# Encoder layer with bidirectional delta-rule heads, biased attention heads, final norm

A Trainium2 kernel in Tile, and a series of changes to it. Each change is traced through the code, then its result is given.

The kernel scales 2048 features of 768 tokens by the input gain and projects them with TensorE matmuls on hi/lo `F32R` splits; the row norm `rB` is applied when each of these projections leaves its PSUM tiles. For eight delta heads the generator `side` transposes k, q and v, builds decay matrices, inverts triangular blocks with DRAM bounces, and then scans four chains that carry a state `S`. Eight attention heads follow, each with a biased softmax over a group of four and a group of two token tiles. `run` emits a projection and calls `advance` after each quarter of it, so generator steps are interleaved with projection matmuls in code order. Dependencies follow that code order, tags with fixed slot counts decide where a tile lives, and the gated head outputs pass through `mixD` to the output projection, the residual add and the final norm.

## The inputs

The reference program's inputs, by name, type and shape:

~~~text
x_prompt: float32 [1, 512, 2048]
x_sample: float32 [1, 256, 2048]
norm_in_gain: float32 [1, 2048]
w_in: float32 [1, 2048, 8224]
conv_w: float32 [1, 5, 3072]
a_log: float32 [1, 2, 8]
dt_bias: float32 [1, 2, 8]
delta_norm_gain: float32 [1, 128]
w_out: float32 [1, 2048, 2048]
final_norm_gain: float32 [2048]
~~~

## The kernel

This version passes the check below.

~~~python
import numpy as np
import concourse.bass as bass
import concourse.tile as tile
from concourse import mybir
F32 = mybir.dt.float32
F32R = mybir.dt.float32r
AF = mybir.ActivationFunctionType
ALU = mybir.AluOpType
AX = mybir.AxisListType
PSUM = bass.MemoryType.PSUM
WPRI = 1500
WBUF = (2, 4)
SUB = lambda nc: nc.vector
P = 128
D = 2048
NK = 16
T = 768
TP, TS = 512, 256
NT = T // P
HALF = T // 2
NH = 8
EPS = 1e-6
DK_SCALE = 128.0 ** -0.5
C_ID, C_GT, C_LT, C_LE, C_GE, C_ONE, C_NF, C_NB = [i * P for i in range(8)]
def constants():
    m = np.arange(P)[:, None]
    i = np.arange(P)[None, :]
    f = np.float32
    neg = f(-1e30)
    return np.concatenate([
        (m == i), (m > i), (m < i), (m <= i), (m >= i), np.ones((P, P)),
        np.where(i < m, neg, 0), np.where(i > m, neg, 0),
    ], axis=1).astype(f)
def bias_tables():
    delta = np.arange(896)[None, :] - 384 - np.arange(P)[:, None]
    a = np.abs(delta)
    cnt = sum(((a % d == 0) & (a <= 64 * d)).astype(np.int64) for d in (1, 4, 16))
    lncnt = np.where(cnt > 0, np.log(np.maximum(cnt, 1)), -1e30)
    return np.stack([lncnt - 2.0 ** -(h + 1) * a for h in range(NH)]).astype(np.float32)
MARK=[]
def MK(label,i):
    MARK.append((label,getattr(i,"name",None) or i.ins.name))
    return i
def encoder_kernel(tc, xT, wt, wab, wo, convw, gain, dngain, fgain, alog, dtb, cst, tabs, yT, dbg=None):
    nc = tc.nc
    V, A, G, PE, SY = nc.vector, nc.scalar, nc.gpsimd, nc.tensor, nc.sync
    dbg = dbg or {}
    mixD = tc.dram_tile([NK, P, T], F32, name="mixD")
    with (
        tc.tile_pool(name="cp", bufs=1) as cp,
        tc.tile_pool(name="xp", bufs=1) as xp,
        tc.tile_pool(name="wp", bufs=1) as wp,
        tc.tile_pool(name="pm", bufs=4, space=PSUM) as pm,
        tc.tile_pool(name="pd", bufs=4, space=PSUM) as pd,
    ):
        def side_ps(name):
            return pd.tile([P, 512], F32, tag="sd", name=name)
        def const(c, n, name, dt=F32):
            t = cp.tile([P, n], F32, name=name)
            SY.dma_start(t, cst[:, c:c + n])
            return t
        g_in = cp.tile([P, NK], F32, name="g_in")
        SY.dma_start(g_in, gain)
        def wsplit(src, name):
            with tc.high_priority(offset=WPRI):
                ws = wp.tile([P, 512], F32, tag="wst", name="st" + name, bufs=WBUF[0])
                SY.dma_start(ws, src)
                r = []
                for j in (0, 1):
                    c = slice(256 * j, 256 * j + 256)
                    hi = wp.tile([P, 256], F32R, tag="whi", name=f"hi{name}{j}", bufs=WBUF[1])
                    A.copy(hi, ws[:, c])
                    lo = wp.tile([P, 256], F32R, tag="wlo", name=f"lo{name}{j}", bufs=WBUF[1])
                    V.tensor_tensor(out=lo, in0=ws[:, c], in1=hi.bitcast(F32), op=ALU.subtract)
                    r.append((hi, lo))
            return r
        xh, xl = [None] * NK, [None] * NK
        def xtiles(k, what):
            xh[k] = xp.tile([P, T], F32R, tag=f"xh{k}", name=f"xh_{what}{k}")
            xl[k] = xp.tile([P, T], F32R, tag=f"xl{k}", name=f"xl_{what}{k}")
        def kstep(ps, hi, lo, c0, m, k, first, last):
            for h in (0, 1):
                PE.matmul(ps[h][:m, :HALF], hi[:, c0:c0 + m], xh[k][:, h * HALF:(h + 1) * HALF], start=first, stop=False)
            for h in (0, 1):
                PE.matmul(ps[h][:m, :HALF], hi[:, c0:c0 + m], xl[k][:, h * HALF:(h + 1) * HALF], start=False, stop=False)
            for h in (0, 1):
                PE.matmul(ps[h][:m, :HALF], lo[:, c0:c0 + m], xh[k][:, h * HALF:(h + 1) * HALF], start=False, stop=last)
        def acc_pair(name):
            return [pm.tile([P, 512], F32, tag="mm", name=f"mm{name}_{h}") for h in (0, 1)]
        rB = cp.tile([P, T], F32, name="rB")
        eps_t = cp.tile([P, 1], F32, name="eps_t")
        V.memset(eps_t, EPS)
        def rms_rows(acc, out, ones):
            for h in (0, 1):
                s = slice(h * HALF, (h + 1) * HALF)
                pr = side_ps(f"rms{h}")
                PE.matmul(pr[:, :HALF], ones, acc[:, s], start=True, stop=True)
                A.activation(out[:, s], pr[:, :HALF], AF.Ln, bias=eps_t, scale=1.0 / D)
            A.activation(out, out, AF.Exp, scale=-0.5)
        with tc.tile_pool(name="sp", bufs=1) as sp:
            KB = 256
            TAGS = dict(f768=(3 * KB, 2), kq=(6 * KB, 2), AT=(6 * KB, 1), intra=(6 * KB, 2), XT=(6 * KB, 1), DN=(896, 1),
                        PB=(4 * KB, 1), PBT=(4 * KB, 1), dec=(2 * KB, 1), ktok=(3 * KB, 2), vtok=(3 * KB, 2),
                        oacc=(3 * KB, 1), cacc=(T + 4, 1), tmp=(256, 1), T3=(384, 1))
            def st(tag, shape, name, dt=F32):
                n, bufs = TAGS[tag]
                t = sp.tile([P, n], dt, tag=tag, name=name, bufs=bufs)
                w = int(np.prod(shape))
                v = t[:, :w]
                if len(shape) == 2:
                    v = v.rearrange("p (a b) -> p a b", a=shape[0])
                elif len(shape) == 3:
                    v = v.rearrange("p (a b c) -> p a b c", a=shape[0], b=shape[1])
                return v
            def f768(name):
                return st("f768", (T,), name)
            ps_k0 = acc_pair("k0")
            ps_ab = [side_ps("ab0"), side_ps("ab1")]
            xacc = f768("xacc")
            spots = ("AT", "intra", "XT", "kq", "kq", "oacc", "ktok", "vtok")
            hab = None
            for k in range(NK):
                xst = st(spots[k % 8], (T,), f"xst{k}")
                SY.dma_start(xst, xT[k])
                if k == 0:
                    wst = st("dec", (512,), "wab")
                    SY.dma_start(wst, wab)
                    hab = [st("PB", (512,), "habh", F32R), st("PBT", (512,), "habl", F32R)]
                    A.copy(hab[0], wst)
                    V.tensor_tensor(out=hab[1], in0=wst, in1=hab[0].bitcast(F32), op=ALU.subtract)
                if k % 4 == 0:
                    hk = wsplit(wt[40][:, k * P:(k + 4) * P], f"k0_{k}")
                xtiles(k, "x")
                A.mul(xh[k], xst, g_in[:, k:k + 1])
                V.scalar_tensor_tensor(out=xl[k], in0=xst, scalar=g_in[:, k:k + 1], in1=xh[k].bitcast(F32),
                                       op0=ALU.mult, op1=ALU.subtract)
                if k == 0:
                    A.activation(xacc, xst, AF.Square)
                else:
                    A.activation(xst, xst, AF.Square)
                    G.tensor_tensor(out=xacc, in0=xacc, in1=xst, op=ALU.add)
                kstep(ps_k0, *hk[k % 4 // 2], (k % 2) * P, P, k, k == 0, k == NK - 1)
                kstep(ps_ab, *hab, k * 32, 32, k, k == 0, k == NK - 1)
            ident = const(C_ID, P, "ident")
            mgl = st("oacc", (2, P), "mgl")
            SY.dma_start(mgl, cst[:, C_GT:C_GT + 2 * P].rearrange("p (a b) -> p a b", a=2))
            m_gt, m_lt = mgl[:, 0], mgl[:, 1]
            m_le = const(C_LE, P, "m_le")
            m_ge = const(C_GE, P, "m_ge")
            ones = const(C_ONE, P, "ones")
            cw = cp.tile([P, 24, 5], F32, name="cw")
            SY.dma_start(cw, convw)
            dng = cp.tile([P, 1], F32, name="dng")
            SY.dma_start(dng, dngain)
            L_r, id_r = [], None
            for nm, m in (("gt", m_gt), ("lt", m_lt)):
                t = cp.tile([P, P], F32R, name="r_" + nm)
                A.copy(t, m)
                L_r.append(t)
            id_r = cp.tile([P, P], F32R, name="id_r")
            A.copy(id_r, ident)
            negm = cp.tile([P, 2, P], F32R, name="negm")
            ngst = f768("ngst")
            SY.dma_start(ngst[:, :2 * P], cst[:, C_NF:C_NF + 2 * P])
            A.copy(negm, ngst[:, :2 * P].rearrange("p (d i) -> p d i", d=2))
            m_in = (m_le, m_ge)
            rms_rows(xacc, rB, ones)
            SH = [P, 2, NT, NH]
            def gt(name, dt=F32, shape=SH):
                return cp.tile(shape, dt, name=name)
            scr = st("AT", (6, 2 * NT * NH), "scr")
            def gtmp(j):
                return scr[:, j].rearrange("p (d t h) -> p d t h", d=2, t=NT)
            abs_ = f768("abs_")
            for h in (0, 1):
                s = slice(h * HALF, (h + 1) * HALF)
                V.tensor_tensor(out=abs_[:32, s], in0=ps_ab[h][:32, :HALF], in1=rB[:32, s], op=ALU.mult)
            pg = side_ps("pg")
            for t in range(NT):
                PE.transpose(pg[:, t * 32:(t + 1) * 32], abs_[:32, t * P:(t + 1) * P], ident[:32, :32])
            raw = scr[:, 4:6].rearrange("p b (d t h) -> p b d t h", d=2, t=NT)
            for ba in (0, 1):
                A.copy(raw[:, ba], pg[:, :NT * 32].rearrange("p (t b d h) -> p b d t h", t=NT, b=2, d=2)[:, ba])
            beta, egc, negegc, eglm, egl = gt("beta"), gt("egc"), gt("negegc"), gt("eglm"), gt("egl")
            w1, w2, w3, w4 = (gtmp(j) for j in range(4))
            fl = lambda t: t.rearrange("p d t h -> p (d t h)")
            A.activation(w1, raw[:, 0], AF.Exp, scale=-1.0)
            V.tensor_scalar(out=w1, in0=w1, scalar1=1.0, scalar2=None, op0=ALU.add)
            V.reciprocal(beta, w1)
            db16 = cp.tile([P, 2, NH], F32, name="db16")
            SY.dma_start(db16.rearrange("p d h -> p (d h)"), dtb.partition_broadcast(P))
            al16 = cp.tile([P, 2, NH], F32, name="al16")
            SY.dma_start(al16.rearrange("p d h -> p (d h)"), alog.partition_broadcast(P))
            xa = w2
            bc = lambda t: t.unsqueeze(2).to_broadcast(SH)
            V.tensor_tensor(out=xa, in0=raw[:, 1], in1=bc(db16), op=ALU.add)
            V.scalar_tensor_tensor(out=fl(w1), in0=fl(xa), scalar=-1.0, in1=fl(xa), op0=ALU.mult, op1=ALU.max)
            A.activation(w1, w1, AF.Exp, scale=-1.0)
            V.tensor_scalar(out=w3, in0=w1, scalar1=2.0, scalar2=None, op0=ALU.add)
            V.reciprocal(w3, w3)
            V.tensor_tensor(out=w1, in0=w1, in1=w3, op=ALU.mult)
            V.tensor_tensor(out=w3, in0=w1, in1=w1, op=ALU.mult)
            V.tensor_scalar(out=w4, in0=w3, scalar1=1.0 / 17, scalar2=None, op0=ALU.mult)
            for n in (15, 13, 11, 9, 7, 5, 3):
                V.scalar_tensor_tensor(out=fl(w4), in0=fl(w4), scalar=1.0 / n, in1=fl(w3), op0=ALU.add, op1=ALU.mult)
            V.scalar_tensor_tensor(out=fl(w4), in0=fl(w4), scalar=1.0, in1=fl(w1), op0=ALU.add, op1=ALU.mult)
            V.tensor_scalar(out=w4, in0=w4, scalar1=2.0, scalar2=None, op0=ALU.mult)
            V.scalar_tensor_tensor(out=fl(w2), in0=fl(xa), scalar=0.0, in1=fl(w4), op0=ALU.max, op1=ALU.add)
            A.activation(al16, al16, AF.Exp)
            V.tensor_scalar(out=al16, in0=al16, scalar1=-1.0, scalar2=None, op0=ALU.mult)
            gg = gt("gg")
            V.tensor_tensor(out=gg, in0=w2, in1=bc(al16), op=ALU.mult)
            ghi, glo = gt("ghi", F32R), gt("glo", F32R)
            A.copy(ghi, gg)
            V.tensor_tensor(out=glo, in0=gg, in1=ghi.bitcast(F32), op=ALU.subtract)
            pg2 = side_ps("pg2")
            nd = NT * NH
            for d in (0, 1):
                rhs = gg[:, d].rearrange("p t h -> p (t h)")
                for j, lhs in enumerate(((m_le, m_ge)[d], (m_gt, m_lt)[d], ones)):
                    o = j * 2 * nd + d * nd
                    PE.matmul(pg2[:, o:o + nd], lhs, rhs, start=True, stop=True)
            for j, t in enumerate((egc, eglm, egl)):
                A.activation(fl(t), pg2[:, j * 2 * nd:(j + 1) * 2 * nd], AF.Exp)
            V.tensor_scalar(out=negegc, in0=egc, scalar1=-1.0, scalar2=None, op0=ALU.mult)
            expo = cp.tile([P, 2 * NT], F32, name="expo")
            V.memset(expo[:, :NT], 0.5)
            V.memset(expo[:, NT:], -0.5)
            if "gate" in dbg:
                for j, t in enumerate((gg, beta, egc, eglm, egl)):
                    SY.dma_start(dbg["gate"][j], fl(t))
            cins = []
            for i in (0,):
                c = cp.tile([P, T + 8], F32, name=f"cin{i}")
                V.memset(c[:, 0:2], 0.0)
                V.memset(c[:, 514:518], 0.0)
                V.memset(c[:, 774:776], 0.0)
                cins.append(c)
            def project(f, post):
                ps = acc_pair(f"f{f}")
                for q in range(4):
                    hl = wsplit(wt[f][:, q * 512:(q + 1) * 512], f"f{f}_{q}")
                    for kk in range(4):
                        k = q * 4 + kk
                        kstep(ps, *hl[kk // 2], (kk % 2) * P, P, k, k == 0, k == NK - 1)
                    if q == 3:
                        post(ps)
                    yield
            n_cin = [0]
            def conv_silu(ps, ctile, dst_p, dst_s):
                cin = cins[0]
                n_cin[0] += 1
                V.tensor_tensor(out=cin[:, 2:386], in0=ps[0][:, :384], in1=rB[:, :384], op=ALU.mult)
                V.tensor_tensor(out=cin[:, 386:514], in0=ps[1][:, :128], in1=rB[:, 384:512], op=ALU.mult)
                V.tensor_tensor(out=cin[:, 518:774], in0=ps[1][:, 128:384], in1=rB[:, 512:768], op=ALU.mult)
                acc = st("cacc", (T + 4,), f"cacc{ctile}")
                w = T + 4
                V.tensor_scalar(out=acc, in0=cin[:, 0:w], scalar1=cw[:, ctile, 0:1], scalar2=None, op0=ALU.mult)
                for j in range(1, 5):
                    V.scalar_tensor_tensor(out=acc, in0=cin[:, j:j + w], scalar=cw[:, ctile, j:j + 1], in1=acc,
                                           op0=ALU.mult, op1=ALU.add)
                A.activation(dst_p, acc[:, :TP].rearrange("p (t i) -> p t i", i=P), AF.Silu)
                A.activation(dst_s, acc[:, TP + 4:].rearrange("p (t i) -> p t i", i=P), AF.Silu)
            def normed(ps, dst, scale=None):
                for h in (0, 1):
                    s = slice(h * HALF, (h + 1) * HALF)
                    if scale is None:
                        V.tensor_tensor(out=dst[:, s], in0=ps[h][:, :HALF], in1=rB[:, s], op=ALU.mult)
                    else:
                        V.scalar_tensor_tensor(out=dst[:, s], in0=ps[h][:, :HALF], scalar=scale, in1=rB[:, s],
                                               op0=ALU.mult, op1=ALU.mult)
            gates = {}
            def gate_post(key):
                def post(ps):
                    g = f768("gate" + key)
                    normed(ps, g)
                    A.activation(g, g, AF.Silu)
                    gates[key] = g
                return post
            tiles6 = ((0, 4), (4, 6))
            def delta_phase():
                dp = sp
                PB = st("PB", (32, 32), "PB")
                PBT = st("PBT", (32, 32), "PBT")
                G.memset(PB, 0.0)
                G.memset(PBT, 0.0)
                XT = st("XT", (2, NT, P), "XT")
                G.memset(XT, 0.0)
                DN = st("DN", (2, NT, 64), "DN")
                G.memset(DN, 0.0)
                DA = [tc.dram_tile([2, 4, NT, 32, 32], F32, name=f"DA{i}") for i in (0, 1)]
                DX = [tc.dram_tile([2, 4, NT, 32, 32], F32, name=f"DX{i}") for i in (0, 1)]
                DD = [tc.dram_tile([2, 4, NT, 32, 32], F32, name=f"DD{i}") for i in (0, 1)]
                kqs, vts = {}, {}
                def q_post(h, slot):
                    def post(ps):
                        if h not in kqs:
                            kqs[h] = st("kq", (NT, 2, P), f"kq{h}")
                        kq = kqs[h]
                        conv_silu(ps, (8 + h) if slot == 0 else h, kq[:, 0:4, slot, :], kq[:, 4:6, slot, :])
                    return post
                def v_post(h):
                    def post(ps):
                        v = f768(f"vT{h}")
                        vts[h] = v
                        v3 = v.rearrange("p (t i) -> p t i", i=P)
                        conv_silu(ps, 16 + h, v3[:, 0:4], v3[:, 4:6])
                    return post
                def side(h):
                    kq, vT = kqs[h], vts[h]
                    ktok = st("ktok", (NT, P), f"ktok{h}")
                    vtok = st("vtok", (NT, P), f"vtok{h}")
                    ss = dp.tile([P, 2 * NT], F32, tag="ss", name=f"ss{h}", bufs=2)
                    for slot in (0, 1):
                        for t0, t1 in tiles6:
                            n = t1 - t0
                            pk = side_ps(f"tr{h}_{slot}{t0}")
                            for t in range(t0, t1):
                                MK(("trk",h),PE.transpose(pk[:, (t - t0) * P:(t - t0 + 1) * P], kq[:, t, slot, :], ident))
                            if slot == 0:
                                A.copy(ktok[:, t0:t1].rearrange("p t i -> p (t i)"), pk[:, :n * P])
                            for t in range(t0, t1):
                                jk = sp.tile([P, P], F32, tag="junk", name=f"jk{h}_{slot}{t}", bufs=1)
                                A.activation(jk, pk[:, (t - t0) * P:(t - t0 + 1) * P], AF.Square,
                                             accum_out=ss[:, slot * NT + t:slot * NT + t + 1])
                            yield
                    V.tensor_scalar(out=ss, in0=ss, scalar1=EPS, scalar2=None, op0=ALU.add)
                    pw = dp.tile([P, 2 * NT], F32, tag="pw", name=f"pw{h}", bufs=2)
                    G.tensor_tensor(out=pw, in0=ss, in1=expo, op=ALU.pow)
                    rk2 = dp.tile([P, NT], F32, tag="rk2", name=f"rk2{h}", bufs=2)
                    V.reciprocal(rk2, ss[:, :NT])
                    rho = dp.tile([P, 2, NT], F32, tag="rho", name=f"rho{h}", bufs=2)
                    nrho = dp.tile([P, 2, NT], F32, tag="nrho", name=f"nrho{h}", bufs=2)
                    rhoe = dp.tile([P, 2, NT], F32, tag="rhoe", name=f"rhoe{h}", bufs=2)
                    V.tensor_tensor(out=rho, in0=beta[:, :, :, h], in1=rk2.unsqueeze(1).to_broadcast([P, 2, NT]), op=ALU.mult)
                    V.tensor_scalar(out=nrho, in0=rho, scalar1=-1.0, scalar2=None, op0=ALU.mult)
                    V.tensor_tensor(out=rhoe, in0=rho, in1=eglm[:, :, :, h], op=ALU.mult)
                    for t0, t1 in tiles6:
                        n = t1 - t0
                        pk = side_ps(f"trv{h}_{t0}")
                        for t in range(t0, t1):
                            PE.transpose(pk[:, (t - t0) * P:(t - t0 + 1) * P], vT[:, t * P:(t + 1) * P], ident)
                        V.tensor_tensor(out=vtok[:, t0:t1], in0=pk[:, :n * P].rearrange("p (t i) -> p t i", i=P),
                                        in1=pw[:, t0:t1].unsqueeze(2).to_broadcast([P, n, P]), op=ALU.mult)
                        yield
                    AT = st("AT", (2, NT, P), f"AT{h}")
                    intra = st("intra", (2, NT, P), f"in{h}")
                    for t0 in range(0, NT, 2):
                        rhl = []
                        for d in (0, 1):
                            rh = dp.tile([P, 2, P], F32R, tag="rh", name=f"rh{h}_{t0}{d}", bufs=1)
                            rl = dp.tile([P, 2, P], F32R, tag="rl", name=f"rl{h}_{t0}{d}", bufs=1)
                            rhl.append((rh, rl))
                            for tt in (0, 1):
                                for dst, gv in ((rh, ghi), (rl, glo)):
                                    G.tensor_scalar(out=dst[:, tt], in0=m_in[d],
                                                    scalar1=gv.bitcast(F32)[:, d, t0 + tt, h:h + 1], scalar2=1.0,
                                                    op0=ALU.mult, op1=ALU.mult)
                        pdc = side_ps(f"dc{h}_{t0}")
                        for d in (0, 1):
                            s = slice(2 * d * P, 2 * (d + 1) * P)
                            PE.matmul(pdc[:, s], id_r, negm[:, d:d + 1].to_broadcast([P, 2, P]), start=True, stop=False)
                            PE.matmul(pdc[:, s], L_r[d], rhl[d][0], start=False, stop=False)
                            PE.matmul(pdc[:, s], L_r[d], rhl[d][1], start=False, stop=True)
                        dec = st("dec", (2, 2, P), f"dec{h}_{t0}")
                        A.activation(dec.rearrange("p d t i -> p (d t i)"), pdc, AF.Exp)
                        pq = side_ps(f"kk{h}_{t0}").rearrange("p (t s i) -> p t s i", t=2, s=2)
                        for tt in (0, 1):
                            MK(("kk",h),PE.matmul(pq[:, tt], kq[:, t0 + tt, 0, :], kq[:, t0 + tt], start=True, stop=True))
                        for d in (0, 1):
                            for tt in (0, 1):
                                V.scalar_tensor_tensor(out=AT[:, d, t0 + tt], in0=pq[:, tt, 0],
                                                       scalar=nrho[:, d, t0 + tt:t0 + tt + 1], in1=dec[:, d, tt],
                                                       op0=ALU.mult, op1=ALU.mult)
                        for d in (0, 1):
                            V.tensor_tensor(out=intra[:, d, t0:t0 + 2], in0=pq[:, :, 1], in1=dec[:, d], op=ALU.mult)
                        yield
                    da, dx, dd = DA[h % 2], DX[h % 2], DD[h % 2]
                    for b in range(4):
                        r = slice(32 * b, 32 * b + 32)
                        for d in (0, 1):
                            SY.dma_start(da[d, b].rearrange("t j i -> j t i"), AT[r, d, :, r])
                    SY.dma_start(PB[0:24], da[0].rearrange("b t j i -> (b t) j i"))
                    SY.dma_start(PBT[64:88], da[1].rearrange("b t j i -> (b t) j i"))
                    E = SUB(nc)
                    MK(("subst0",h),E.tensor_copy(PB[64:88], PBT[64:88].rearrange("p j i -> p i j")))
                    tmp = st("tmp", (256,), f"tmp{h}")
                    for j in range(1, 31):
                        n = 31 - j
                        tv = tmp[:88, :j * n].rearrange("p (c i) -> p c i", i=n)
                        E.tensor_tensor(out=tv, in0=PB[:88, j:j + 1, j + 1:].to_broadcast([88, j, n]),
                                        in1=PB[:88, 0:j, j:j + 1].to_broadcast([88, j, n]), op=ALU.mult)
                        E.tensor_tensor(out=PB[:88, 0:j, j + 1:], in0=PB[:88, 0:j, j + 1:], in1=tv, op=ALU.add)
                    E.memset(PB.rearrange("p a b -> p (a b)")[:88, 0:1024:33], 1.0)
                    MK(("subst1",h),E.tensor_copy(PBT[:88], PB[:88].rearrange("p a b -> p b a")))
                    for d, (tx, td) in enumerate(((PB, PBT), (PBT, PB))):
                        r = slice(64 * d, 64 * d + 24)
                        SY.dma_start(dx[d].rearrange("b t j i -> (b t) j i"), tx[r])
                        SY.dma_start(dd[d].rearrange("b t j i -> (b t) j i"), td[r])
                    for d in (0, 1):
                        for b in range(4):
                            r = slice(32 * b, 32 * b + 32)
                            SY.dma_start(XT[r, d, :, r], dx[d, b].rearrange("t j i -> j t i"))
                            if b in ((0, 1, 2), (1, 2, 3))[d]:
                                c = 32 * (b % 2)
                                SY.dma_start(DN[r, d, :, c:c + 32], dd[d, b].rearrange("t j i -> j t i"))
                    yield
                    p1 = side_ps(f"m1_{h}")
                    p1v = p1[:, :NT * 32].rearrange("p (t i) -> p t i", i=32)
                    B = lambda n: slice(32 * n, 32 * n + 32)
                    for t in range(NT):
                        for g in (0, 1):
                            lo_, hi_ = B(2 * g), B(2 * g + 1)
                            MK(("m1",h),PE.matmul(p1v[hi_, t], AT[lo_, 0, t, hi_], DN[lo_, 0, t, 0:32], start=True, stop=True))
                            PE.matmul(p1v[lo_, t], AT[hi_, 1, t, lo_], DN[hi_, 1, t, 32:64], start=True, stop=True)
                    T1 = st("T3", (NT, 64), f"T1_{h}")[:, :, 0:32]
                    A.copy(T1, p1v)
                    yield
                    py = side_ps(f"m2_{h}")
                    pyt = py[:, :NT * 32].rearrange("p (t i) -> p t i", i=32)
                    pyn = side_ps(f"m2n_{h}")[:, :NT * 32].rearrange("p (t i) -> p t i", i=32)
                    for t in range(NT):
                        for g in (0, 1):
                            lo_, hi_ = B(2 * g), B(2 * g + 1)
                            PE.matmul(pyt[lo_, t], T1[hi_, t], XT[hi_, 0, t, hi_], start=True, stop=True)
                            PE.matmul(pyt[hi_, t], T1[lo_, t], XT[lo_, 1, t, lo_], start=True, stop=True)
                        PE.matmul(pyn[B(1), t], XT[B(1), 0, t, B(1)], T1[B(1), t], start=True, stop=True)
                        PE.matmul(pyn[B(2), t], XT[B(2), 1, t, B(2)], T1[B(2), t], start=True, stop=True)
                    A.copy(DN[B(1), 0, :, 0:32], pyn[B(1)])
                    A.copy(DN[B(2), 1, :, 32:64], pyn[B(2)])
                    for g in (0, 1):
                        lo_, hi_ = B(2 * g), B(2 * g + 1)
                        V.tensor_copy(XT[lo_, 0, :, hi_], pyt[lo_])
                        V.tensor_copy(XT[hi_, 1, :, lo_], pyt[hi_])
                    yield
                    p3 = side_ps(f"m3_{h}")[:, :NT * 64].rearrange("p (t i) -> p t i", i=64)
                    U, W = slice(0, 64), slice(64, 128)
                    for t in range(NT):
                        PE.matmul(p3[W, t], AT[U, 0, t, W], DN[U, 0, t], start=True, stop=True)
                        PE.matmul(p3[U, t], AT[W, 1, t, U], DN[W, 1, t], start=True, stop=True)
                    T3 = st("T3", (NT, 64), f"T3_{h}")
                    A.copy(T3, p3)
                    yield
                    p4 = side_ps(f"m4_{h}")[:, :NT * 64].rearrange("p (t i) -> p t i", i=64)
                    for t in range(NT):
                        MK(("m4",h),PE.matmul(p4[U, t], T3[W, t], XT[W, 0, t, W], start=True, stop=True))
                        PE.matmul(p4[W, t], T3[U, t], XT[U, 1, t, U], start=True, stop=True)
                    V.tensor_copy(XT[U, 0, :, W], p4[U])
                    V.tensor_copy(XT[W, 1, :, U], p4[W])
                    yield
                    if h == 0 and "XT" in dbg:
                        SY.dma_start(dbg["XT"], XT)
                        SY.dma_start(dbg["AT"], AT)
                        SY.dma_start(dbg["intra"], intra)
                        SY.dma_start(dbg["kq"], kq)
                    oacc = st("oacc", (NT, P), f"oa{h}")
                    seen = set()
                    chains = [dict(d=d, ts=ts if d == 0 else ts[::-1], S=None, c=ci)
                              for ci, (ts, d) in enumerate(((list(range(4)), 0), (list(range(4)), 1), ([4, 5], 0), ([4, 5], 1)))]
                    for s in range(4):
                        live = [c for c in chains if s < len(c["ts"])]
                        for c in live:
                            d, t = c["d"], c["ts"][s]
                            c["nm"] = f"{h}_{d}_{t}"
                            if s == 0:
                                c["R"] = vtok[:, t]
                                continue
                            pk = side_ps("ks" + c["nm"])
                            c["pk"] = pk
                            PE.matmul(pk[:, :P], kq[:, t, 0, :], c["S"], start=True, stop=True)
                            PE.matmul(pk[:, P:2 * P], kq[:, t, 1, :], c["S"], start=True, stop=True)
                            R = dp.tile([P, P], F32, tag="R", name="R" + c["nm"], bufs=2)
                            V.scalar_tensor_tensor(out=R, in0=pk[:, :P], scalar=negegc[:, d, t, h:h + 1], in1=vtok[:, t],
                                                   op0=ALU.mult, op1=ALU.add)
                            c["R"] = R
                            sc = egc[:, d, t, h:h + 1]
                            if t in seen:
                                V.scalar_tensor_tensor(out=oacc[:, t], in0=pk[:, P:2 * P], scalar=sc, in1=oacc[:, t],
                                                       op0=ALU.mult, op1=ALU.add)
                            else:
                                A.mul(oacc[:, t], pk[:, P:2 * P], sc)
                                seen.add(t)
                            yield
                        for c in live:
                            d, t = c["d"], c["ts"][s]
                            pY = side_ps("Y" + c["nm"])
                            MK(("Y",h),PE.matmul(pY[:, :P], XT[:, d, t], c["R"], start=True, stop=True))
                            z = dp.tile([P, P], F32, tag="z", name="z" + c["nm"], bufs=2)
                            A.mul(z, pY[:, :P], rho[:, d, t:t + 1])
                            c["z"] = z
                            if s < len(c["ts"]) - 1:
                                z2 = dp.tile([P, P], F32, tag="z2", name="z2" + c["nm"], bufs=2)
                                V.tensor_scalar(out=z2, in0=pY[:, :P], scalar1=rhoe[:, d, t:t + 1], scalar2=None, op0=ALU.mult)
                                c["z2"] = z2
                            yield
                            pO = side_ps("O" + c["nm"])
                            if s < len(c["ts"]) - 1:
                                PE.matmul(pO[:, P:2 * P], ktok[:, t], c["z2"], start=True, stop=True)
                            PE.matmul(pO[:, :P], intra[:, d, t], z, start=True, stop=True)
                            if s < len(c["ts"]) - 1:
                                if s == 0:
                                    Sn = dp.tile([P, P], F32, tag=f"S{c['c']}", name="S" + c["nm"], bufs=1)
                                    A.copy(Sn, pO[:, P:2 * P])
                                else:
                                    Sn = c["S"]
                                    V.scalar_tensor_tensor(out=Sn, in0=Sn, scalar=egl[:, d, t, h:h + 1],
                                                           in1=pO[:, P:2 * P], op0=ALU.mult, op1=ALU.add)
                                c["S"] = Sn
                            if t in seen:
                                V.tensor_tensor(out=oacc[:, t], in0=oacc[:, t], in1=pO[:, :P], op=ALU.add)
                            else:
                                A.copy(oacc[:, t], pO[:, :P])
                                seen.add(t)
                            yield
                    mo = dp.tile([P, NT], F32, tag="mo", name=f"mo{h}", bufs=2)
                    for t in range(NT):
                        jk = sp.tile([P, P], F32, tag="junk", name=f"jo{h}_{t}", bufs=1)
                        A.activation(jk, oacc[:, t], AF.Square, accum_out=mo[:, t:t + 1])
                    cq = dp.tile([P, NT], F32, tag="cq", name=f"cq{h}", bufs=2)
                    V.tensor_scalar(out=cq, in0=pw[:, NT:], scalar1=DK_SCALE, scalar2=None, op0=ALU.mult)
                    V.tensor_tensor(out=mo, in0=mo, in1=cq, op=ALU.mult)
                    V.tensor_tensor(out=mo, in0=mo, in1=cq, op=ALU.mult)
                    V.tensor_scalar(out=mo, in0=mo, scalar1=1.0 / P, scalar2=EPS, op0=ALU.mult, op1=ALU.add)
                    G.tensor_tensor(out=mo, in0=mo, in1=expo[:, NT:], op=ALU.pow)
                    V.tensor_tensor(out=mo, in0=mo, in1=cq, op=ALU.mult)
                    V.tensor_tensor(out=oacc, in0=oacc, in1=mo.unsqueeze(2).to_broadcast([P, NT, P]), op=ALU.mult)
                    yield
                    while ("d", h) not in gates_ready():
                        yield
                    g = gates.pop(f"d{h}")
                    mx = g
                    for t0, t1 in tiles6:
                        n = t1 - t0
                        po = side_ps(f"tro{h}_{t0}")
                        for t in range(t0, t1):
                            MK(("tro",h),PE.transpose(po[:, (t - t0) * P:(t - t0 + 1) * P], oacc[:, t], ident))
                        V.scalar_tensor_tensor(out=mx[:, t0 * P:t1 * P], in0=po[:, :n * P], scalar=dng[:, 0:1],
                                               in1=g[:, t0 * P:t1 * P], op0=ALU.mult, op1=ALU.mult)
                        yield
                    MK(("mix",h),SY.dma_start(mixD[NH + h], mx))
                return q_post, v_post, side
            def gates_ready():
                return {(k[0], int(k[1:])) for k in gates}
            def attn_phase():
                qkv = {}
                def post_of(h, what):
                    def post(ps):
                        if what == "v":
                            t = f768(f"av{h}")
                        elif what == "q":
                            qkv[h, "qk"] = st("kq", (2, T), f"aqk{h}")
                            t = qkv[h, "qk"][:, 0]
                        else:
                            t = qkv.pop((h, "qk"))[:, 1]
                        normed(ps, t, DK_SCALE if what == "q" else None)
                        qkv[h, what] = t
                    return post
                def side(h):
                    qT, kT, vT = (qkv.pop((h, w)) for w in "qkv")
                    tab = st("DN", (896,), f"tab{h}")
                    SY.dma_start(tab, tabs[h])
                    Vt = st(("ktok", "vtok")[h % 2], (NT, P), f"Vt{h}")
                    ou = st("oacc", (T,), f"ou{h}")
                    for t0, t1 in tiles6:
                        n = t1 - t0
                        pv = side_ps(f"av{h}_{t0}")
                        for t in range(t0, t1):
                            PE.transpose(pv[:, (t - t0) * P:(t - t0 + 1) * P], vT[:, t * P:(t + 1) * P], ident)
                        A.copy(Vt[:, t0:t1].rearrange("p t i -> p (t i)"), pv[:, :n * P])
                        yield
                    for t0, t1 in tiles6:
                        n = t1 - t0
                        w = n * P
                        if n == 4:
                            PTs = [st("AT", (2, w), f"PTa{h}"), st("intra", (2, w), f"PTb{h}")]
                        else:
                            PTs = [st("XT", (2, w), f"PTc{h}")]
                        def scores(qi):
                            t = t0 + qi
                            pS = side_ps(f"S{h}_{t}")
                            PE.matmul(pS[:, :w], qT[:, t * P:(t + 1) * P], kT[:, t0 * P:t1 * P], start=True, stop=True)
                            s = st(("PB", "PBT", "dec")[(h * NT + t) % 3], (512,), f"s{h}_{t}")
                            m = sp.tile([P, 4], F32, tag="m", name=f"m{h}_{t}", bufs=3)
                            o = 384 - P * qi
                            V.tensor_tensor_reduce(out=s[:, :w], in0=pS[:, :w], in1=tab[:, o:o + w], scale=1.0, scalar=-3e38,
                                                   op0=ALU.add, op1=ALU.max, accum_out=m[:, 0:1])
                            V.tensor_scalar(out=m[:, 1:2], in0=m[:, 0:1], scalar1=-1.0, scalar2=None, op0=ALU.mult)
                            A.activation(s[:, :w], s[:, :w], AF.Exp, bias=m[:, 1:2], accum_out=m[:, 2:3])
                            V.reciprocal(m[:, 3:4], m[:, 2:3])
                            V.tensor_scalar(out=s[:, :w], in0=s[:, :w], scalar1=m[:, 3:4], scalar2=None, op0=ALU.mult)
                            return s
                        def flip(qi, s):
                            pT = side_ps(f"T{h}_{t0}_{qi}")
                            for kj in range(n):
                                PE.transpose(pT[:, kj * P:(kj + 1) * P], s[:, kj * P:(kj + 1) * P], ident)
                            for j, PT in enumerate(PTs):
                                A.copy(PT[:, :, qi * P:(qi + 1) * P],
                                       pT[:, 2 * j * P:2 * (j + 1) * P].rearrange("p (k i) -> p k i", i=P))
                        prev = None
                        for qi in range(n):
                            s = scores(qi)
                            yield
                            if prev is not None:
                                flip(*prev)
                                yield
                            prev = (qi, s)
                        flip(*prev)
                        yield
                        pO = side_ps(f"o{h}_{t0}")
                        for kj in range(n):
                            PE.matmul(pO[:, :w], Vt[:, t0 + kj], PTs[kj // 2][:, kj % 2], start=(kj == 0), stop=(kj == n - 1))
                        A.copy(ou[:, t0 * P:t1 * P], pO[:, :w])
                        yield
                    while ("a", h) not in gates_ready():
                        yield
                    g = gates.pop(f"a{h}")
                    mx = g
                    V.tensor_tensor(out=mx, in0=ou, in1=g, op=ALU.mult)
                    SY.dma_start(mixD[h], mx)
                    yield
                return post_of, side
            sides = []
            def advance(n):
                for _ in range(n):
                    if not sides:
                        return
                    if next(sides[0], StopIteration) is StopIteration:
                        sides.pop(0)
            def drain():
                while sides:
                    advance(1)
            def run(f, post, n):
                for _ in project(f, post):
                    advance(n)
            q_post, v_post, dside = delta_phase()
            q_post(0, 0)(ps_k0)
            SD, SA = 6, 4
            post_of, aside = attn_phase()
            late = None
            for h in range(NH):
                if h:
                    run(40 + h, q_post(h, 0), SD)
                run(32 + h, q_post(h, 1), SD)
                run(48 + h, v_post(h), SD)
                sides.append(dside(h))
                if h:
                    run(56 + h - 1, gate_post(f"d{h - 1}"), SD)
            for h in range(NH):
                run(h, post_of(h, "q"), SA)
                run(8 + h, post_of(h, "k"), SA)
                run(16 + h, post_of(h, "v"), SA)
                sides.append(aside(h))
                if h == 0:
                    run(56 + NH - 1, gate_post(f"d{NH - 1}"), SA)
                else:
                    run(24 + h - 1, gate_post(f"a{h - 1}"), SA)
            run(24 + NH - 1, gate_post(f"a{NH - 1}"), SA)
            drain()
            korder = [NH + i for i in range(NH)] + list(range(NH))
            first = [acc_pair("o0"), acc_pair("o1")]
            for i, k in enumerate(korder):
                ms = f768(f"mst{k}")
                SY.dma_start(ms, mixD[k])
                xtiles(k, "m")
                A.copy(xh[k], ms)
                V.tensor_tensor(out=xl[k], in0=ms, in1=xh[k].bitcast(F32), op=ALU.subtract)
                if i % 4 == 0:
                    hl = [wsplit(wo[n][:, i * P:(i + 4) * P], f"o{n}_{i}") for n in (0, 1)]
                for n in (0, 1):
                    kstep(first[n], *hl[n][i % 4 // 2], (i % 2) * P, P, k, i == 0, i == NK - 1)
        if "mix" in dbg:
            SY.dma_start(dbg["mix"], mixD)
        with tc.tile_pool(name="op", bufs=1) as op:
            fg = op.tile([P, NK], F32, name="fg")
            SY.dma_start(fg, fgain)
            yacc = op.tile([P, T], F32, name="yacc")
            ys = []
            for n in range(NK):
                res = op.tile([P, T], F32, tag="res", name=f"res{n}", bufs=2)
                SY.dma_start(res, xT[n])
                if n < 2:
                    ps = first[n]
                else:
                    ps = acc_pair(f"o{n}")
                    for q in range(4):
                        hl = wsplit(wo[n][:, q * 512:(q + 1) * 512], f"o{n}_{q}")
                        for kk in range(4):
                            i = q * 4 + kk
                            kstep(ps, *hl[kk // 2], (kk % 2) * P, P, korder[i], i == 0, i == NK - 1)
                y = op.tile([P, T], F32, tag=f"y{n}", name=f"y{n}")
                ys.append(y)
                for h in (0, 1):
                    s = slice(h * HALF, (h + 1) * HALF)
                    V.tensor_tensor(out=y[:, s], in0=ps[h][:, :HALF], in1=res[:, s], op=ALU.add)
                if n == 0:
                    A.activation(yacc, y, AF.Square)
                else:
                    A.activation(res, y, AF.Square)
                    V.tensor_tensor(out=yacc, in0=yacc, in1=res, op=ALU.add)
            rF = op.tile([P, T], F32, name="rF")
            rms_rows(yacc, rF, ones)
            for n in range(NK):
                V.scalar_tensor_tensor(out=ys[n], in0=ys[n], scalar=fg[:, n:n + 1], in1=rF, op0=ALU.mult, op1=ALU.mult)
                SY.dma_start(yT[n], ys[n])
def layout(i):
    f = {k: np.asarray(v) for k, v in i.items()}
    x = np.concatenate([f["x_prompt"].reshape(TP, D), f["x_sample"].reshape(TS, D)], axis=0)
    w = f["w_in"][0]
    wo = f["w_out"][0]
    c = np.ascontiguousarray
    return {
        "xT": c(x.T.reshape(NK, P, T)),
        "wt": c(w[:, :8192].reshape(NK, P, 64, P).transpose(2, 1, 0, 3).reshape(64, P, D)),
        "wab": c(w[:, 8192:].reshape(NK, P, 32).transpose(1, 0, 2).reshape(P, 512)),
        "wo": c(np.concatenate([wo[D // 2:], wo[:D // 2]], axis=0).reshape(NK, P, NK, P).transpose(2, 1, 0, 3).reshape(NK, P, D)),
        "convw": c(f["conv_w"][0].reshape(5, 24, P).transpose(2, 1, 0)),
        "gain": c(f["norm_in_gain"][0].reshape(NK, P).T),
        "dngain": c(f["delta_norm_gain"][0].reshape(P, 1)),
        "fgain": c(f["final_norm_gain"].reshape(NK, P).T),
        "alog": c(f["a_log"][0].reshape(16)),
        "dtb": c(f["dt_bias"][0].reshape(16)),
        "cst": constants(),
        "tabs": bias_tables(),
    }
def kernel(**inputs):
    import concourse.bacc as bacc
    from concourse.bass_utils import run_bass_kernel_spmd
    arrays = layout(inputs)
    nc = bacc.Bacc("TRN2", target_bir_lowering=False, num_devices=1)
    aps = {n: nc.dram_tensor("in_" + n, a.shape, F32, kind="ExternalInput").ap() for n, a in arrays.items()}
    yT = nc.dram_tensor("out_yT", (NK, P, T), F32, kind="ExternalOutput").ap()
    with tile.TileContext(nc) as tc:
        encoder_kernel(tc, **aps, yT=yT)
    r = run_bass_kernel_spmd(nc, [{"in_" + n: a for n, a in arrays.items()}], core_ids=[0])
    y = r.results[0]["out_yT"].reshape(D, T).T
    return np.ascontiguousarray(y[:TP]).reshape(1, TP, D), np.ascontiguousarray(y[TP:]).reshape(1, TS, D)
~~~

## The check

Each version is built for the chip and then run in the instruction-level simulator with its race detector on. The run must end, and the outputs must be finite and agree with the reference within bounds. A version can fail by a data race (a PSUM bank conflict among them), a semaphore race, a deadlock, NaN or inf, wrong values, a read of memory that it has not written, or a refusal by the build. The simulator fills memory that was never written with NaN and refuses most reads of bytes that still belong to an earlier tile. Tile gives a tile its slot at its first write; tiles of one tag take their slots in the order in which the code first writes them, while other ready work may be reordered; a deadlock over slots is found when the kernel is built.

## Change 1, to the kernel above

~~~diff
--- before.py
+++ after.py
@@ -53,8 +53,8 @@
         tc.tile_pool(name="pm", bufs=4, space=PSUM) as pm,
         tc.tile_pool(name="pd", bufs=4, space=PSUM) as pd,
     ):
-        def side_ps(name):
-            return pd.tile([P, 512], F32, tag="sd", name=name)
+        def side_ps(name, tag="sa"):
+            return pd.tile([P, 512], F32, tag=tag, name=name, bufs=2)
         def const(c, n, name, dt=F32):
             t = cp.tile([P, n], F32, name=name)
             SY.dma_start(t, cst[:, c:c + n])
@@ -115,7 +115,7 @@
             def f768(name):
                 return st("f768", (T,), name)
             ps_k0 = acc_pair("k0")
-            ps_ab = [side_ps("ab0"), side_ps("ab1")]
+            ps_ab = [side_ps("ab0", "sb"), side_ps("ab1", "sb")]
             xacc = f768("xacc")
             spots = ("AT", "intra", "XT", "kq", "kq", "oacc", "ktok", "vtok")
             hab = None
@@ -291,7 +291,7 @@
                 DA = [tc.dram_tile([2, 4, NT, 32, 32], F32, name=f"DA{i}") for i in (0, 1)]
                 DX = [tc.dram_tile([2, 4, NT, 32, 32], F32, name=f"DX{i}") for i in (0, 1)]
                 DD = [tc.dram_tile([2, 4, NT, 32, 32], F32, name=f"DD{i}") for i in (0, 1)]
-                kqs, vts = {}, {}
+                kqs, vts, scan_in = {}, {}, {}
                 def q_post(h, slot):
                     def post(ps):
                         if h not in kqs:
@@ -453,6 +453,11 @@
                         SY.dma_start(dbg["AT"], AT)
                         SY.dma_start(dbg["intra"], intra)
                         SY.dma_start(dbg["kq"], kq)
+                    scan_in[h] = (kq, ktok, vtok, XT, intra, rho, rhoe, pw)
+                def scan(h):
+                    while h not in scan_in:
+                        yield
+                    kq, ktok, vtok, XT, intra, rho, rhoe, pw = scan_in.pop(h)
                     oacc = st("oacc", (NT, P), f"oa{h}")
                     seen = set()
                     chains = [dict(d=d, ts=ts if d == 0 else ts[::-1], S=None, c=ci)
@@ -465,7 +470,7 @@
                             if s == 0:
                                 c["R"] = vtok[:, t]
                                 continue
-                            pk = side_ps("ks" + c["nm"])
+                            pk = side_ps("ks" + c["nm"], "sb")
                             c["pk"] = pk
                             PE.matmul(pk[:, :P], kq[:, t, 0, :], c["S"], start=True, stop=True)
                             PE.matmul(pk[:, P:2 * P], kq[:, t, 1, :], c["S"], start=True, stop=True)
@@ -531,14 +536,14 @@
                     mx = g
                     for t0, t1 in tiles6:
                         n = t1 - t0
-                        po = side_ps(f"tro{h}_{t0}")
+                        po = side_ps(f"tro{h}_{t0}", "sb")
                         for t in range(t0, t1):
                             MK(("tro",h),PE.transpose(po[:, (t - t0) * P:(t - t0 + 1) * P], oacc[:, t], ident))
                         V.scalar_tensor_tensor(out=mx[:, t0 * P:t1 * P], in0=po[:, :n * P], scalar=dng[:, 0:1],
                                                in1=g[:, t0 * P:t1 * P], op0=ALU.mult, op1=ALU.mult)
                         yield
                     MK(("mix",h),SY.dma_start(mixD[NH + h], mx))
-                return q_post, v_post, side
+                return q_post, v_post, side, scan
             def gates_ready():
                 return {(k[0], int(k[1:])) for k in gates}
             def attn_phase():
@@ -590,7 +595,7 @@
                             V.tensor_scalar(out=s[:, :w], in0=s[:, :w], scalar1=m[:, 3:4], scalar2=None, op0=ALU.mult)
                             return s
                         def flip(qi, s):
-                            pT = side_ps(f"T{h}_{t0}_{qi}")
+                            pT = side_ps(f"T{h}_{t0}_{qi}", "sb")
                             for kj in range(n):
                                 PE.transpose(pT[:, kj * P:(kj + 1) * P], s[:, kj * P:(kj + 1) * P], ident)
                             for j, PT in enumerate(PTs):
@@ -606,7 +611,7 @@
                             prev = (qi, s)
                         flip(*prev)
                         yield
-                        pO = side_ps(f"o{h}_{t0}")
+                        pO = side_ps(f"o{h}_{t0}", "sb")
                         for kj in range(n):
                             PE.matmul(pO[:, :w], Vt[:, t0 + kj], PTs[kj // 2][:, kj % 2], start=(kj == 0), stop=(kj == n - 1))
                         A.copy(ou[:, t0 * P:t1 * P], pO[:, :w])
@@ -619,20 +624,19 @@
                     SY.dma_start(mixD[h], mx)
                     yield
                 return post_of, side
-            sides = []
+            sides = ([], [])
             def advance(n):
                 for _ in range(n):
-                    if not sides:
-                        return
-                    if next(sides[0], StopIteration) is StopIteration:
-                        sides.pop(0)
+                    for q in sides:
+                        if q and next(q[0], StopIteration) is StopIteration:
+                            q.pop(0)
             def drain():
-                while sides:
+                while sides[0] or sides[1]:
                     advance(1)
             def run(f, post, n):
                 for _ in project(f, post):
                     advance(n)
-            q_post, v_post, dside = delta_phase()
+            q_post, v_post, dside, dscan = delta_phase()
             q_post(0, 0)(ps_k0)
             SD, SA = 6, 4
             post_of, aside = attn_phase()
@@ -642,14 +646,15 @@
                     run(40 + h, q_post(h, 0), SD)
                 run(32 + h, q_post(h, 1), SD)
                 run(48 + h, v_post(h), SD)
-                sides.append(dside(h))
+                sides[0].append(dside(h))
+                sides[1].append(dscan(h))
                 if h:
                     run(56 + h - 1, gate_post(f"d{h - 1}"), SD)
             for h in range(NH):
                 run(h, post_of(h, "q"), SA)
                 run(8 + h, post_of(h, "k"), SA)
                 run(16 + h, post_of(h, "v"), SA)
-                sides.append(aside(h))
+                sides[1].append(aside(h))
                 if h == 0:
                     run(56 + NH - 1, gate_post(f"d{NH - 1}"), SA)
                 else:
~~~

The change gives the side PSUM tiles two tags of two slots each, and splits the delta side generator into `side` and `scan`, advanced alternately from two queues. Two things are to be checked: whether every `scan(h)` read of `XT` is issued before `side(h + 1)` overwrites it, and whether the four `R` writes of a step can finish with two `R` slots and `pk` on two "sb" slots.

`side` yields 4 times for k and q, 2 for v, 3 for `t0` and 5 for inversion and merges. Its first `XT` write falls in call 10, and `scan_in[h]` is set in call 15. `scan` yields 8, 12, 6 and 6 times in its steps, so its last `pY` matmul, the last `XT` reader, is in segment 31. A delta `run` gives 24 advances. `scan(0)` starts at advance 15 and reads `XT` last at 45; `side(1)` is appended after 72. For later heads the gate arrives after 18 advances, `scan(h - 1)` ends at 21, `scan(h)` starts at 22 and reads last at 52; `side(h + 1)` is appended after 96. Every read precedes the overwrite, which waits for it.

In step 1 the first two `pk` drain into two `R` slots and `oacc`. The third and fourth `pk` take the "sb" slots, and the third `R` waits for the first `pY`. That `pY` is on "sa", whose step 0 tiles drain into `z`, `z2`, `S` and `oacc`. It runs and frees an `R` slot; the second `pY` frees the other.

Verdict: it passes the check.

Result: the version passed the check.

## Change 2, on top of change 1

~~~diff
--- before.py
+++ after.py
@@ -474,7 +474,7 @@
                             c["pk"] = pk
                             PE.matmul(pk[:, :P], kq[:, t, 0, :], c["S"], start=True, stop=True)
                             PE.matmul(pk[:, P:2 * P], kq[:, t, 1, :], c["S"], start=True, stop=True)
-                            R = dp.tile([P, P], F32, tag="R", name="R" + c["nm"], bufs=2)
+                            R = dp.tile([P, P], F32, tag="R", name="R" + c["nm"], bufs=4)
                             V.scalar_tensor_tensor(out=R, in0=pk[:, :P], scalar=negegc[:, d, t, h:h + 1], in1=vtok[:, t],
                                                    op0=ALU.mult, op1=ALU.add)
                             c["R"] = R
@@ -488,7 +488,7 @@
                             yield
                         for c in live:
                             d, t = c["d"], c["ts"][s]
-                            pY = side_ps("Y" + c["nm"])
+                            pY = side_ps("Y" + c["nm"], "sb")
                             MK(("Y",h),PE.matmul(pY[:, :P], XT[:, d, t], c["R"], start=True, stop=True))
                             z = dp.tile([P, P], F32, tag="z", name="z" + c["nm"], bufs=2)
                             A.mul(z, pY[:, :P], rho[:, d, t:t + 1])
@@ -498,7 +498,7 @@
                                 V.tensor_scalar(out=z2, in0=pY[:, :P], scalar1=rhoe[:, d, t:t + 1], scalar2=None, op0=ALU.mult)
                                 c["z2"] = z2
                             yield
-                            pO = side_ps("O" + c["nm"])
+                            pO = side_ps("O" + c["nm"], "sb")
                             if s < len(c["ts"]) - 1:
                                 PE.matmul(pO[:, P:2 * P], ktok[:, t], c["z2"], start=True, stop=True)
                             PE.matmul(pO[:, :P], intra[:, d, t], z, start=True, stop=True)
~~~

The change raises the `R` buffers from two to four and moves the `pY` and `pO` tiles of `scan` from tag "sa" to tag "sb". Two things are to be checked: whether every `pk` of a step can leave its "sb" slot before the first `pY` needs one, and whether each `pY` and `pO` is released without waiting on a later "sb" tile.

In step 1 four live chains write four `pk` tiles before the first `pY`. Each `pk` has two readers: the op that writes `R` and the op that writes `oacc[:, t]`. Step 0 takes `c["R"] = vtok[:, t]`, so step 1 is the first of a head to write `R` tiles, and its four writes meet four slots. Steps 2 and 3 write two each. An older `R` in a slot is read by a `pY` matmul that stands earlier in the code. All `pk` tiles therefore drain, two at a time, and both "sb" slots come free for `pY`.

From there "sb" alternates `pY`, `pO`, `pY`, `pO`. A `pY` is read into `z` and, before a chain's last step, `z2`, with two slots each. Such a slot was last used at least two chains back and is freed by that chain's `pO` matmuls, which are earlier in "sb". A `pO` is read into `S` and `oacc`; `S` is rewritten in place after the `pk` matmuls that read it, also earlier. No release needs a later "sb" tile.

Verdict: it passes the check.

Result: the version passed the check.

## Change 3, on top of change 2

~~~diff
--- before.py
+++ after.py
@@ -595,7 +595,7 @@
                             V.tensor_scalar(out=s[:, :w], in0=s[:, :w], scalar1=m[:, 3:4], scalar2=None, op0=ALU.mult)
                             return s
                         def flip(qi, s):
-                            pT = side_ps(f"T{h}_{t0}_{qi}", "sb")
+                            pT = side_ps(f"T{h}_{t0}_{qi}")
                             for kj in range(n):
                                 PE.transpose(pT[:, kj * P:(kj + 1) * P], s[:, kj * P:(kj + 1) * P], ident)
                             for j, PT in enumerate(PTs):
@@ -611,7 +611,7 @@
                             prev = (qi, s)
                         flip(*prev)
                         yield
-                        pO = side_ps(f"o{h}_{t0}", "sb")
+                        pO = side_ps(f"o{h}_{t0}")
                         for kj in range(n):
                             PE.matmul(pO[:, :w], Vt[:, t0 + kj], PTs[kj // 2][:, kj % 2], start=(kj == 0), stop=(kj == n - 1))
                         A.copy(ou[:, t0 * P:t1 * P], pO[:, :w])
~~~

The change moves the attention tiles `pT` in `flip` and `pO` from tag "sb" to tag "sa", where `pv` and `pS` already are. Two things are to be checked: whether each `pS` can be read out into its `s` buffer without waiting on a `pT` that comes later in "sa", and whether `pT` and `pO` can be drained into `PTs` and `ou` without waiting on a later "sa" tile.

For a group of four the code writes "sa" in the order pS0, pS1, pT0, pS2, pT1, pS3, pT2, pT3, `pO`. Each `pS` has one reader, `V.tensor_tensor_reduce`, which writes `s`. The three tags "PB", "PBT" and "dec" have one slot each and are taken by `(h * NT + t) % 3`, so an `s` reuses the slot of three scores before. That slot is freed by the transposes into pT of that score: pT0 for pS3, three places earlier. The tiles that `side` left in these tags have their last accesses before `aside(0)` begins. Each `pS` drains on earlier work alone.

A `pT` is copied into `PTs` on "AT" and "intra", or on "XT" for the group of two. The holder before it is the delta phase's tile or an earlier head's `PTs`, whose readers, the `pO` matmuls, are earlier in the queue. `pO` reads `PTs` filled from earlier `pT` tiles and is copied into `ou`; the "oacc" slot was last read before `aside(h)` started. Two "sa" slots pass from tile to tile.

Verdict: it passes the check.

Result: the version passed the check.

## Change 4, on top of change 2

~~~diff
--- before.py
+++ after.py
@@ -498,7 +498,7 @@
                                 V.tensor_scalar(out=z2, in0=pY[:, :P], scalar1=rhoe[:, d, t:t + 1], scalar2=None, op0=ALU.mult)
                                 c["z2"] = z2
                             yield
-                            pO = side_ps("O" + c["nm"], "sb")
+                            pO = side_ps("O" + c["nm"])
                             if s < len(c["ts"]) - 1:
                                 PE.matmul(pO[:, P:2 * P], ktok[:, t], c["z2"], start=True, stop=True)
                             PE.matmul(pO[:, :P], intra[:, d, t], z, start=True, stop=True)
~~~

The change moves the `pO` tile of `scan` from tag "sb" to tag "sa", leaving `pk` and `pY` on "sb". Two things are to be checked: whether `pO` gets and frees its "sa" slot without waiting on a later "sa" tile of `side`, and whether each `pY` can leave "sb" through the two `z` and two `z2` buffers, which the `pO` matmuls release.

`scan(h)` starts once `side(h)` has set `scan_in[h]`, after its last "sa" tile `p4` was copied into `XT`. From the gate run on, `scan(h)` starts at advance 22 and writes its last `pO` in segment 32, at advance 53, while `side(h + 1)` is appended after 96. For head 0 the numbers are 15, 46 and 72. The two "sa" tiles before a `pO` are thus tiles of `side(h)` or earlier `pO` tiles. A `pO` is read into `S` and `oacc[:, t]`, and neither op touches another "sa" tile, so each slot is obtained and freed on earlier work.

`pY` is read into `z` and, before a chain's last step, `z2`. With two slots, a new `z` needs the one written two chains earlier, and its reader is that chain's `pO` matmul. That matmul stands earlier in the code and needs no slot but one of "sa", so it runs even while two `pY` tiles fill "sb". The buffers come free and `pY` leaves. Four `R` slots hold all four `R` of step 1, so `pk` leaves "sb" too.

Verdict: it passes the check.

Result: the version passed the check.

## Change 5, on top of change 2

~~~diff
--- before.py
+++ after.py
@@ -115,7 +115,7 @@
             def f768(name):
                 return st("f768", (T,), name)
             ps_k0 = acc_pair("k0")
-            ps_ab = [side_ps("ab0", "sb"), side_ps("ab1", "sb")]
+            ps_ab = [side_ps("ab0"), side_ps("ab1")]
             xacc = f768("xacc")
             spots = ("AT", "intra", "XT", "kq", "kq", "oacc", "ktok", "vtok")
             hab = None
~~~

The change allocates the two `ps_ab` accumulators under tag "sa" instead of tag "sb". Two things are to be checked: whether `pr` in `rms_rows` can get an "sa" slot before `abs_`, which needs `rB`, has read `ps_ab`, and whether both `ps_ab` tiles keep their slots undisturbed through all `NK` steps of `kstep`.

`side_ps` is called in the order "ab0", "ab1", then `rms0` in `rms_rows`, all now on tag "sa" with two slots. The two `ps_ab` tiles take both at their first matmuls. Their only reader after the loop is `V.tensor_tensor(out=abs_[:32, s], in0=ps_ab[h][:32, :HALF], in1=rB[:32, s], op=ALU.mult)`. `rB` is written by `rms_rows(xacc, rB, ones)`: an `AF.Ln` that reads `pr`, then an `AF.Exp` over the whole row.

The first `pr` matmul needs a third "sa" slot. A slot comes free only after `abs_` has read `ps_ab`; `abs_` needs `rB`; `rB` needs `pr`. The circle is closed with 2 of 2 slots held, and no reordering opens it.

The accumulators themselves stay intact. A `[P, 512]` F32 tile is 2 KiB per partition, one whole bank by the Trainium skill's page "PSUM — Partial Sum Buffer", so no other tile's `start=True` reaches their bits. They finish all 16 steps and then hold their slots for good. Every projection post that multiplies by `rB` waits behind them, and the build deadlocks.

Verdict: it deadlocks.

Result: the version deadlocked.

~~~text
DeadlockException: Deadlock detected!
Tile tab0_9993 (needed by I-9994, InstDMACopy from kernel.py::566) is waiting for a slot of tag 'DN' of pool 'sp' (bufs=1); all of that tag's slots are held by DN_557.
Tile rms0_475 (needed by I-476, InstMatmult from kernel.py::97) is waiting for a slot of tag 'sa' of pool 'pd' (bufs=2); all of that tag's slots are held by ab0_83, ab1_84.
Tile mmf48_0_726 (needed by I-738, InstMatmult from kernel.py::83) is waiting for a slot of tag 'mm' of pool 'pm' (bufs=4); all of that tag's slots are held by mmf32_0_577, mmf32_1_578, mmk0_0_81, mmk0_1_82.
Tile hif48_20_798 (needed by I-799, InstTensorCopy from kernel.py::72) is waiting for a slot of tag 'whi' of pool 'wp' (bufs=4); all of that tag's slots are held by hif48_00_730, hif48_01_734, hif48_10_764, hif48_11_768.
[cut]
~~~

## Change 6, to the kernel above

~~~diff
--- before.py
+++ after.py
@@ -53,8 +53,8 @@
         tc.tile_pool(name="pm", bufs=4, space=PSUM) as pm,
         tc.tile_pool(name="pd", bufs=4, space=PSUM) as pd,
     ):
-        def side_ps(name):
-            return pd.tile([P, 512], F32, tag="sd", name=name)
+        def side_ps(name, tag="sa"):
+            return pd.tile([P, 512], F32, tag=tag, name=name, bufs=2)
         def const(c, n, name, dt=F32):
             t = cp.tile([P, n], F32, name=name)
             SY.dma_start(t, cst[:, c:c + n])
@@ -291,7 +291,7 @@
                 DA = [tc.dram_tile([2, 4, NT, 32, 32], F32, name=f"DA{i}") for i in (0, 1)]
                 DX = [tc.dram_tile([2, 4, NT, 32, 32], F32, name=f"DX{i}") for i in (0, 1)]
                 DD = [tc.dram_tile([2, 4, NT, 32, 32], F32, name=f"DD{i}") for i in (0, 1)]
-                kqs, vts = {}, {}
+                kqs, vts, scan_in = {}, {}, {}
                 def q_post(h, slot):
                     def post(ps):
                         if h not in kqs:
@@ -453,6 +453,11 @@
                         SY.dma_start(dbg["AT"], AT)
                         SY.dma_start(dbg["intra"], intra)
                         SY.dma_start(dbg["kq"], kq)
+                    scan_in[h] = (kq, ktok, vtok, XT, intra, rho, rhoe, pw)
+                def scan(h):
+                    while h not in scan_in:
+                        yield
+                    kq, ktok, vtok, XT, intra, rho, rhoe, pw = scan_in.pop(h)
                     oacc = st("oacc", (NT, P), f"oa{h}")
                     seen = set()
                     chains = [dict(d=d, ts=ts if d == 0 else ts[::-1], S=None, c=ci)
~~~

The change puts every `side_ps` tile on tag "sa" with two slots, and moves the scan part of `side` into a separate generator `scan` fed through `scan_in`. Two things are to be checked: whether `pr` in `rms_rows` can get an "sa" slot while `ps_ab` awaits `rB`, and whether `scan` is run for each head so that `mixD[NH + h]` is written before it is read.

`side_ps` now gives every tile the default tag "sa" with `bufs=2`. `ps_ab = [side_ps("ab0"), side_ps("ab1")]` is written first in the `NK` loop and takes both slots. The tiles are released by the two `abs_` ops, which multiply `ps_ab[h]` by `rB`. `rB` comes from `rms_rows`, whose matmul writes `pr = side_ps(f"rms{h}")`, a third "sa" tile. So `pr` waits for a slot, the slot for `abs_`, `abs_` for `rB`, and `rB` for `pr`: a circle with 2 of 2 slots held.

The second place is a fault too. The write `SY.dma_start(mixD[NH + h], mx)` now stands inside `scan`, while `delta_phase` still ends in `return q_post, v_post, side` and the caller appends `dside(h)` but no `scan`. `side` stops after filling `scan_in[h]`, so the delta rows of `mixD` stay unwritten, and `SY.dma_start(ms, mixD[k])` would load them for `k` from `NH` up.

That load happens only when the kernel runs. The slot circle is met first, because slots are settled while the kernel is built.

Verdict: it deadlocks.

Result: the version deadlocked.

~~~text
DeadlockException: Deadlock detected!
Tile tab0_8279 (needed by I-8280, InstDMACopy from kernel.py::566) is waiting for a slot of tag 'DN' of pool 'sp' (bufs=1); all of that tag's slots are held by DN_557.
Tile rms0_475 (needed by I-476, InstMatmult from kernel.py::97) is waiting for a slot of tag 'sa' of pool 'pd' (bufs=2); all of that tag's slots are held by ab0_83, ab1_84.
Tile mmf48_0_726 (needed by I-738, InstMatmult from kernel.py::83) is waiting for a slot of tag 'mm' of pool 'pm' (bufs=4); all of that tag's slots are held by mmf32_0_577, mmf32_1_578, mmk0_0_81, mmk0_1_82.
Tile hif48_20_798 (needed by I-799, InstTensorCopy from kernel.py::72) is waiting for a slot of tag 'whi' of pool 'wp' (bufs=4); all of that tag's slots are held by hif48_00_730, hif48_01_734, hif48_10_764, hif48_11_768.
[cut]
~~~

## Change 7, on top of change 2

~~~diff
--- before.py
+++ after.py
@@ -474,7 +474,7 @@
                             c["pk"] = pk
                             PE.matmul(pk[:, :P], kq[:, t, 0, :], c["S"], start=True, stop=True)
                             PE.matmul(pk[:, P:2 * P], kq[:, t, 1, :], c["S"], start=True, stop=True)
-                            R = dp.tile([P, P], F32, tag="R", name="R" + c["nm"], bufs=4)
+                            R = dp.tile([P, P], F32, tag="R", name="R" + c["nm"], bufs=2)
                             V.scalar_tensor_tensor(out=R, in0=pk[:, :P], scalar=negegc[:, d, t, h:h + 1], in1=vtok[:, t],
                                                    op0=ALU.mult, op1=ALU.add)
                             c["R"] = R
~~~

The change lowers the `R` buffers in `scan` from four to two, with `pk`, `pY` and `pO` all on tag "sb". Two things are to be checked: whether the third and fourth `R` of a step can be written before the first `pY` needs an "sb" slot, and whether each `R` slot is reused only after the `pY` matmul that reads it.

Step 1 has four live chains, at t = 1, 2, 5 and 4, and the first loop writes their four `pk` tiles on "sb" before the second loop writes any `pY`. Step 0 used `vtok` for `c["R"]`, so the `R` slots are free. The first two `pk` are read into two `R` tiles and `oacc` and leave "sb". The third and fourth `pk` then take both "sb" slots. The third `pk` leaves only when its own `R` is written, and that write needs one of two `R` slots.

Those slots hold the `R` of t = 1 and t = 2. Each is read by `PE.matmul(pY[:, :P], XT[:, d, t], c["R"], start=True, stop=True)`, and a slot is released only after all its accessors, so none is reused too soon.

That protection closes the circle. The third `R` waits for the first `pY` matmul; that `pY` waits for an "sb" slot; 2 of 2 are held by the third and fourth `pk`; the third waits for its `R`, and the fourth's `R` comes after it. Nothing more in step 1 can proceed, and the build deadlocks.

Verdict: it deadlocks.

Result: the version deadlocked.

~~~text
DeadlockException: Deadlock detected!
Tile tab0_9993 (needed by I-9994, InstDMACopy from kernel.py::566) is waiting for a slot of tag 'DN' of pool 'sp' (bufs=1); all of that tag's slots are held by DN_557.
Tile rh1_01_2010 (needed by I-2012, InstTensorScalarPtr from kernel.py::356) is waiting for a slot of tag 'rh' of pool 'sp' (bufs=1); all of that tag's slots are held by rh1_00_2004.
Tile rl1_01_2011 (needed by I-2013, InstTensorScalarPtr from kernel.py::356) is waiting for a slot of tag 'rl' of pool 'sp' (bufs=1); all of that tag's slots are held by rl1_00_2005.
Tile tr1_10_1927 (needed by I-1928, InstMatmult from kernel.py::319) is waiting for a slot of tag 'sa' of pool 'pd' (bufs=2); all of that tag's slots are held by tr1_00_1905, tr1_04_1919.
[cut]
~~~
